# A change to a kernel

A Trainium2 kernel in Tile. Each change is traced through the code before it is run; then its result is given, and at the end why.

## The inputs

From the reference program:

~~~python
D_MODEL = 2048
BATCH = 1
SEQ = 256
DEPTH = 1
HEAD_DIM = 64
A_Q_HEADS = 12
A_KV_HEADS = 4
A_GROUP = A_Q_HEADS // A_KV_HEADS
WINDOW = 128
BLOCK = 128
B_HEADS = 12
C_HEADS = 4
C_HEAD_DIM = 128
MEM_TOKENS = 256
N_BRANCHES = 3
A_WIDTH = A_Q_HEADS * HEAD_DIM
A_KV_WIDTH = A_KV_HEADS * HEAD_DIM
B_WIDTH = B_HEADS * HEAD_DIM
C_WIDTH = C_HEADS * C_HEAD_DIM
EPS = 1e-6
NEG = -1e30
IN_SIZES = (A_WIDTH, A_KV_WIDTH, A_KV_WIDTH, A_WIDTH,
            B_WIDTH, B_WIDTH, B_WIDTH, B_WIDTH, B_HEADS,
            C_WIDTH, C_WIDTH,
            N_BRANCHES * D_MODEL)
IN_WIDTH = sum(IN_SIZES)
IN_OFFSETS = tuple(int(o) for o in np.cumsum(IN_SIZES)[:-1])
N_MEM = 256
CONV_WIDTH = D_MODEL // 2
CONV_K = 3
HG_HEADS = 8
HG_KEY_DIM = 128
HG_VAL_DIM = D_MODEL // 2 // HG_HEADS
HG_FWIDTH = HG_HEADS * HG_KEY_DIM
HG_VWIDTH = HG_HEADS * HG_VAL_DIM
HG_CHUNK = 64
LOG_TINY = 1e-30
MEM_HEADS = 4
MEM_HEAD_DIM = D_MODEL // 2 // MEM_HEADS
BRANCH_WIDTH = D_MODEL // 2
def setup_inputs(seed=0):
    out = dict(first_inputs(seed))
    for name, value in second_inputs(seed + 1).items():
        if name != "x":
            out[name + "_2"] = value
    return out
def setup_inputs(seed=0):
    import zlib
    import numpy as np
    out = dict(_drawn_inputs(seed))
    spreads = {}
    factors = {'norm_gain': 6.48,
     'mem_norm_gain': 8.0,
     'q_gain_a': 8.0,
     'k_gain_a': 8.0,
     'sinks_a': 54.904,
     'q_gain_b': 8.0,
     'k_gain_b': 8.0,
     'q_gain_c': 8.0,
     'k_gain_c': 8.0,
     'hg_norm_w_2': 200.0,
     'norm_mix_post_2': 104.276,
     'norm_mem_2': 200.0,
     'norm_ffn_pre_2': 77.742,
     'norm_ffn_post_2': 165.503,
     'conv_ffn_b_2': 200.0,
     'conv_mix_w_2': 4.508,
     'norm_mix_pre_2': 8.0,
     'mem_2': 2.878,
     'w_mem_kv_2': 2.872}
    for name, (base, spread) in spreads.items():
        noise = np.random.default_rng([zlib.crc32(name.encode()), seed]).standard_normal(out[name].shape)
        drawn = base * np.exp(spread * noise) if base else spread * noise
        out[name] = __import__('jax').numpy.asarray(drawn.astype(out[name].dtype))
    for name, factor in factors.items():
        out[name] = (out[name] * factor).astype(out[name].dtype)
    return out
~~~

## The kernel

This version passes the check below. Parts that the changes do not touch are left out, as marked.

~~~python
from contextlib import ExitStack
import concourse.bass as bass
import concourse.tile as tile
from concourse import mybir
from concourse._compat import with_exitstack
from concourse.masks import make_identity
F32 = mybir.dt.float32
F32R = mybir.dt.float32r
BF16 = mybir.dt.bfloat16
I8 = mybir.dt.int8
U8 = mybir.dt.uint8
AF = mybir.ActivationFunctionType
ALU = mybir.AluOpType
AX = mybir.AxisListType
P = 128
S = 256
D = 2048
NP = 8
KP = 4
UC = 256
EPS = 1e-6
NEG = -1e30
FFN = 5632
LN2_60 = 41.58883083359672
TWO_60 = float(2 ** 60)
class Kern:
    TAGS = {"h": 16, "m": 16, "ya": 8, "yb": 8, "ym": 8, "z": 8, "w": 5, "s": 3, "pt": 2, "e": 4}
    BANKS = {"u": 3, "m": 1, "a": 2, "b": 1, "o": 1}
    BOOST = 1500
    def __init__(self, ctx, tc):
        self.tc = tc
        self.nc = tc.nc
        pool = lambda name, **kw: ctx.enter_context(tc.tile_pool(name=name, bufs=1, **kw))
        self.cp = pool("const")
        self.wp = pool("weights")
        self.hp = pool("acts")
        self.pp = pool("psum", space=bass.MemoryType.PSUM)
        self.n = 0
        self.now = 0
        self.jobs = []
        self.exps = True
    def const(self, shape, dt=F32, name="c"):
        self.n += 1
        return self.cp.tile(shape, dt, name=f"{name}{self.n}", tag=f"{name}{self.n}")
    def t(self, tag, dt=F32, shape=None):
        self.n += 1
        return self.hp.tile(shape or [P, 2, S], dt, name=f"{tag}{self.n}", tag=tag,
                            bufs=self.TAGS[tag])
    def of(self, tag):
        return lambda dt=F32: self.t(tag, dt)
    def w(self):
        return self.t("w")
    def e(self, shape=None):
        return self.t("e", shape=shape or [P, S])
    def small(self, cols, name="sm", bufs=6, p=P):
        self.n += 1
        return self.hp.tile([p, cols], F32, name=f"{name}{self.n}", tag=name, bufs=bufs)
    def stat(self):
        return self.small(2, "st", 12)
    def ps(self, tag, shape=None):
        self.n += 1
        return self.pp.tile(shape or [P, 2, S], F32, name=f"{tag}{self.n}", tag=tag,
                            bufs=self.BANKS[tag])
    def first(self):
        return self.tc.high_priority(offset=self.BOOST)
    def exp_ln(self):
        self.tc.keep_in_program_order(
            self.nc.scalar.preload_act_table_set("natural_log_exp_and_others"))
    def sigmoid(self, out, x):
        with self.first():
            self.nc.scalar.activation(out, x, AF.Sigmoid)
            if self.jobs or self.exps:
                self.exp_ln()
    def start(self, gen, delay=0):
        job = [self.now + delay, gen]
        self.jobs.append(job)
        if delay == 0:
            self.step(job)
        return job
    def step(self, job):
        while True:
            try:
                wait = next(job[1])
            except StopIteration:
                self.jobs.remove(job)
                return
            if wait:
                job[0] = self.now + wait
                return
    def tick(self):
        self.now += 1
        for job in list(self.jobs):
            if job[0] <= self.now:
                self.step(job)
    def finish(self, jobs=None):
        while any(j in self.jobs for j in (list(self.jobs) if jobs is None else jobs)):
            self.tick()
    def piece(self, srcs, nk, cols):
        nc = self.nc
        self.n += 1
        raw = self.wp.tile([P, KP, UC], F32, name=f"raw{self.n}", tag="raw", bufs=4)[:, :nk, :cols]
        wh = self.wp.tile([P, KP, UC], F32R, name=f"wh{self.n}", tag="wh", bufs=4)[:, :nk, :cols]
        wl = self.wp.tile([P, KP, UC], F32R, name=f"wl{self.n}", tag="wl", bufs=4)[:, :nk, :cols]
        with self.first():
            for c0, src in srcs:
                n = src.shape[2]
                nc.sync.dma_start(out=raw[:, :, c0:c0 + n], in_=src)
            nc.scalar.copy(wh, raw)
            nc.vector.tensor_tensor(wl, raw, wh.bitcast(F32), op=ALU.subtract)
        return wh, wl
    def unit(self, W, kt, c0, acts, tok=False, perm=None, cols=UC, before=None):
        nc = self.nc
        ps = self.ps("u")
        first, made = True, 0
        for k0 in range(0, kt, KP):
            nk = min(KP, kt - k0)
            if perm is None:
                srcs = [(0, W[:, k0:k0 + nk, c0:c0 + cols])]
            else:
                srcs = [(d, W[:, k0:k0 + nk, s:s + n]) for d, s, n in perm]
            wh, wl = self.piece(srcs, nk, cols)
            order = [(m, j) for m in range(2 if cols > P else 1) for j in range(nk)]
            if before is not None:
                order.sort(key=lambda mj: mj[1] // 2)
            for m, j in order:
                kk = k0 + j
                if before is not None and m == 0 and j % 2 == 0:
                    while made < min(kk // 2 + 2, kt // 2):
                        before(made)
                        made += 1
                xh = acts[kk // 2][0][:, kk % 2, :]
                xl = acts[kk // 2][1][:, kk % 2, :]
                last = k0 + nk == kt and (m, j) == order[-1]
                if tok:
                    out = ps[:, m, :cols]
                    ts = slice(m * P, (m + 1) * P)
                    ops = ((xh[:, ts], wh[:, j, :]), (xh[:, ts], wl[:, j, :]),
                           (xl[:, ts], wh[:, j, :]))
                else:
                    n = min(P, cols)
                    out = ps[:n, m, :]
                    ms = slice(m * P, m * P + n)
                    ops = ((wh[:, j, ms], xh), (wh[:, j, ms], xl), (wl[:, j, ms], xh))
                for i, (a, b) in enumerate(ops):
                    nc.tensor.matmul(out, lhsT=a, rhs=b, start=first, stop=last and i == 2,
                                     skip_group_check=True)
                    first = False
            if k0 + nk < kt:
                self.tick()
        return ps
    def split(self, src, alloc):
        hi, lo = alloc(F32R), alloc(F32R)
        with self.first():
            self.nc.scalar.copy(hi, src)
            self.nc.vector.tensor_tensor(lo, src, hi.bitcast(F32), op=ALU.subtract)
        return hi, lo
    def rsqrt(self, out, ms):
        t = self.stat() if out.shape[-1] <= 4 else self.t("w", shape=list(out.shape))
        self.nc.scalar.activation(out, ms, AF.Ln, bias=self.eps[:out.shape[0]])
        self.nc.vector.tensor_scalar(t, ms, EPS, None, op0=ALU.add)
        self.rsqrt_end(out, t)
    def rsqrt_end(self, out, t):
        nc = self.nc
        nc.scalar.activation(out, out, AF.Exp, scale=-0.5)
        nc.vector.tensor_tensor(t, t, out, op=ALU.mult)
        nc.vector.scalar_tensor_tensor(t, t, -0.5, out, op0=ALU.mult, op1=ALU.mult)
        nc.vector.scalar_tensor_tensor(out, t, 1.5, out, op0=ALU.add, op1=ALU.mult)
    def rs_of(self, ss):
        nc = self.nc
        with self.first():
            ms, rs = self.stat(), self.small(2, "rs", 6)
            nc.vector.tensor_reduce(ms, ss.rearrange("p (t c) -> p t c", t=2), axis=AX.X,
                                    op=ALU.add)
            nc.scalar.activation(rs, ms, AF.Ln, bias=self.eps, scale=1.0 / D)
            nc.vector.tensor_scalar(ms, ms, 1.0 / D, EPS, op0=ALU.mult, op1=ALU.add)
            self.rsqrt_end(rs, ms)
        return rs
    def squares(self, ss, x, c):
        for t in range(2):
            self.n += 1
            junk = self.hp.tile([P, UC], BF16, name=f"junk{self.n}", tag="junk", bufs=1)
            self.nc.scalar.activation(junk, x[:, t, :], AF.Square,
                                      accum_out=ss[:, t * NP + c:t * NP + c + 1])
    def sums(self):
        return self.small(2 * NP, "ss", 3)
    def load_rows(self, src, alloc, eng):
        nat = []
        for c in range(NP):
            x = alloc()
            eng.dma_start(out=x, in_=src[:, :, c * UC:(c + 1) * UC])
            nat.append(x)
        return nat
    def turned(self, x, c, gain, alloc):
        nc = self.nc
        tp = self.ps("boaa"[c % 4])
        for f in range(2):
            for t in range(2):
                nc.tensor.transpose(tp[:, f, t * P:(t + 1) * P], x[:, t, f * P:(f + 1) * P],
                                    self.ident)
        hi, lo = alloc(F32R), alloc(F32R)
        with self.first():
            for f in range(2):
                gc = gain[:, 2 * c + f:2 * c + f + 1]
                nc.scalar.mul(hi[:, f, :], tp[:, f, :], gc)
                nc.vector.scalar_tensor_tensor(lo[:, f, :], tp[:, f, :], gc,
                                               hi[:, f, :].bitcast(F32), op0=ALU.mult,
                                               op1=ALU.subtract)
        return hi, lo
    def normed(self, nat, rs, gain, allocs, out):
        for c, x in enumerate(nat):
            for t in range(2):
                self.nc.vector.tensor_scalar(x[:, t, :], x[:, t, :], rs[:, t:t + 1], None,
                                             op0=ALU.mult)
            yield 1
            out.append(self.turned(x, c, gain, allocs[c % len(allocs)]))
    def spread(self, rs, RS):
        nc = self.nc
        ps = self.ps("m", [P, S])
        for t in range(2):
            dg = self.e([P, P])
            nc.vector.tensor_scalar(dg, self.ident, rs[:, t:t + 1], None, op0=ALU.mult)
            nc.tensor.matmul(ps[:, t * P:(t + 1) * P], lhsT=self.ones, rhs=dg, start=True,
                             stop=True)
        nc.vector.tensor_copy(RS, ps)
    def head_norm(self, ps, ones, gain, tag, scale=None):
        nc = self.nc
        out = self.t(tag)
        def job():
            src = ps
            if scale is not None:
                src = self.w()
                nc.vector.tensor_tensor(src, ps, scale, op=ALU.mult)
            with self.first():
                sq = self.w()
                nc.scalar.activation(sq, src, AF.Square)
            yield 2
            ms = self.ps("m")
            nc.tensor.matmul(ms.rearrange("p a b -> p (a b)"), lhsT=ones,
                             rhs=sq.rearrange("p a b -> p (a b)"), start=True, stop=True)
            with self.first():
                r = self.w()
                self.rsqrt(r, ms)
                nc.vector.scalar_tensor_tensor(out, src, gain, r, op0=ALU.mult, op1=ALU.mult)
        self.start(job())
        self.tick()
        return out
    def gated(self, out_ps, sz, hi, lo):
        nc = self.nc
        y = self.e(list(sz.shape))
        nc.vector.tensor_tensor(y, out_ps, sz, op=ALU.mult)
        nc.scalar.copy(hi, y)
        nc.vector.tensor_tensor(lo, y, hi.bitcast(F32), op=ALU.subtract)
    def silu(self, ps, tag):
        nc = self.nc
        out = self.t(tag)
        with self.first():
            sg = self.w()
            self.sigmoid(sg, ps)
            nc.vector.tensor_tensor(out, ps, sg, op=ALU.mult)
        self.tick()
        return out
    def copied(self, ps, tag, scale=None):
        out = self.t(tag)
        with self.first():
            if scale is None:
                self.nc.scalar.copy(out, ps)
            elif isinstance(scale, float):
                self.nc.scalar.mul(out, ps, scale)
            else:
                for t in range(2):
                    self.nc.scalar.mul(out[:, t, :], ps[:, t, :], scale[:, t:t + 1])
        self.tick()
        return out
    def windowed_pt(self, s):
        nc = self.nc
        tp = self.ps("b", [P, 3 * P])
        for i in range(3):
            nc.tensor.transpose(tp[:, i * P:(i + 1) * P], s[:, i * P:(i + 1) * P], self.ident)
        pt = self.t("pt", shape=[P, 3 * P])
        nc.vector.tensor_copy(pt, tp)
        return pt
    def softmax(self, sc):
# ... lines 283 to 295 left out
    def full_pt(self, p):
        nc = self.nc
        tp = self.ps("b")
        for k in range(2):
            for t in range(2):
                nc.tensor.transpose(tp[:, k, t * P:(t + 1) * P], p[:, t, k * P:(k + 1) * P],
                                    self.ident)
        pt = self.t("pt")
        nc.vector.tensor_copy(pt, tp)
        return pt
@with_exitstack
def body(ctx, tc, ins, out, dbg=None):
    nc = tc.nc
    K = Kern(ctx, tc)
    ctx.enter_context(tc.manual_schedule(engines={mybir.EngineType.PE}))
    a = ins
    col = lambda t, i: t[:, i:i + 1]
    kview = lambda w: w.rearrange("(k p) n -> p k n", p=P)
    tok = lambda v: v[0].rearrange("(t p) d -> p t d", p=P)
    rows = lambda v: v.rearrange("o (r c) -> (o r) c", c=P)
    rows3 = lambda v: v.rearrange("o j (r c) -> (o j r) c", c=P)
    nc.scalar.preload_act_table_set("natural_log_exp_and_others")
    K.eps = K.const([P, 1], name="eps")
    nc.vector.memset(K.eps, EPS)
    K.ident = K.const([P, P], name="ident")
    with tc.high_priority():
        make_identity(nc, K.ident)
    def columns(parts, name, eng, bank="b"):
        raw = K.e([P, P])
        n = 0
        for src in parts:
            nr, w = src.shape
            for i in range(P // w):
                eng.dma_start(out=raw[n:n + nr, i * w:(i + 1) * w], in_=src)
            n += nr
        tp = K.ps(bank, [P, P])
        nc.tensor.transpose(tp[:, :n], raw[:n, :], K.ident[:n, :n])
        res = K.const([P, n], name=name)
        nc.vector.tensor_copy(res, tp[:, :n])
        return res
    g_mem = columns([rows(a["mem_norm_gain"])], "v0", nc.sync)
    ones = K.ones = K.const([P, P], name="ones")
    nc.vector.memset(ones, 1.0)
    ones_h = K.const([P, P], name="onesh")
    nc.vector.memset(ones_h, 1.0 / P)
    ones_b = K.const([P, P], name="onesb")
    nc.vector.memset(ones_b, 0.0)
    for i in range(2):
        nc.vector.memset(ones_b[i * 64:(i + 1) * 64, i * 64:(i + 1) * 64], 1.0 / 64)
    w_in = kview(a["w_in"][0])
    wm = kview(a["w_mem_kv"][0])
    mem = K.load_rows(tok(a["mem"]), K.of("ya"), nc.scalar)
    memh = []
    ss = K.sums()
    def turn_mem(c):
        memh.append(K.turned(mem[c], c, g_mem, K.of("m")))
        K.squares(ss, mem[c], c)
    mk_ps = [K.unit(wm, 16, 0, memh, before=turn_mem)]
    rs_mem = K.rs_of(ss)
    RSm = K.small(S, "RS", 1)
    xn = K.load_rows(tok(a["x"]), K.of("ym"), nc.sync)
    v1 = columns([rows(a["norm_gain"]), rows(a["norm_mix_pre_2"]), rows(a["norm_mem_2"]),
                  rows(a["norm_ffn_pre_2"]), rows(a["hg_lower_bounds_2"]), rows(a["hg_norm_w_2"]),
                  a["q_gain_a"], a["k_gain_a"], a["q_gain_b"], a["k_gain_b"], a["q_gain_c"],
                  a["k_gain_c"], rows3(a["conv_mix_w_2"])], "v1", nc.gpsimd)
    g_x, g_mix, g_mem2, g_ffn = [v1[:, 16 * i:16 * i + 16] for i in range(4)]
    lbT, hgw, hgain, conv_mix = v1[:, 64:72], v1[:, 72:80], v1[:, 80:86], v1[:, 86:110]
    ssx = K.sums()
    for c in range(NP):
        K.squares(ssx, xn[c], c)
    rs_x = K.rs_of(ssx)
    K.spread(rs_mem, RSm)
    RSb = RSm.unsqueeze(1).broadcast_to([P, 2, S])
    hx = []
    x_job = K.start(K.normed(xn, rs_x, g_x, [K.of("h")], hx), 1)
    mk = [K.head_norm(mk_ps[0], ones_h, col(hgain, 5), "ym", RSb)]
    mk.append(K.head_norm(K.unit(wm, 16, UC, memh), ones_h, col(hgain, 5), "ym", RSb))
    mv = [K.copied(K.unit(wm, 16, 512 + c * UC, memh, tok=True), "ym", rs_mem) for c in range(2)]
    K.finish([x_job])
    hg_q = K.const([P, 3], name="hgq")
    for i, f in enumerate((0.125, 0.125, float(P ** -0.5))):
        nc.vector.tensor_scalar(col(hg_q, i), col(hgain, 2 * i), f, None, op0=ALU.mult)
    sinks = K.const([P, 12], name="sink")
    nc.gpsimd.dma_start(out=sinks, in_=a["sinks_a"][0].partition_broadcast(P))
    bfor = K.const([12, 1], name="bfor")
    nc.gpsimd.dma_start(out=bfor, in_=a["b_forget"].rearrange("o h -> h o"))
    cw = a["conv_ffn_w_2"]
    v2 = columns([rows(cw[:, 0, :]), rows(cw[:, 1, :])], "v2", nc.gpsimd)
    v3 = columns([rows(cw[:, 2, :]), rows(a["conv_ffn_b_2"])], "v3", nc.gpsimd)
    yh = {}
    def causal_probs(s, nm, dx):
        den = K.stat()
        for t, sl in ((0, slice(0, P)), (1, slice(P, 3 * P))):
            nc.scalar.activation(s[:, sl], s[:, sl], AF.Exp, bias=nm[:, t:t + 1],
                                 accum_out=den[:, t:t + 1])
        if dx is not None:
            e = K.stat()
            nc.scalar.activation(e, nm, AF.Exp, bias=dx)
            nc.vector.tensor_tensor(den, den, e, op=ALU.add)
        r = K.stat()
        nc.vector.reciprocal(r, den)
        for t, sl in ((0, slice(0, P)), (1, slice(P, 3 * P))):
            nc.vector.tensor_scalar(s[:, sl], s[:, sl], r[:, t:t + 1], None, op0=ALU.mult)
    def causal_pv(h, pt, pv, vpad):
        nc.tensor.matmul(pv, lhsT=vpad[:, 0, :], rhs=pt[:, :S], start=h % 2 == 0, stop=False,
                         skip_group_check=True)
        nc.tensor.matmul(pv[:, P:], lhsT=vpad[:, 1, :], rhs=pt[:, S:], start=False,
                         stop=h % 2 == 1, skip_group_check=True)
    def scores(sc, q, k):
        nc.tensor.matmul(sc[:, :P], lhsT=q[:, :P], rhs=k[:, :P], start=True, stop=True)
        nc.tensor.matmul(sc[:, P:], lhsT=q[:, P:], rhs=k, start=True, stop=True)
    def gate_y(pv, u, sz, name):
        if u % 2 == 0:
            yh.setdefault(name, []).append((K.t("y" + name, F32R), K.t("y" + name, F32R)))
        hi, lo = yh[name][-1]
        K.gated(pv, sz[u // 2][:, u % 2, :], hi[:, u % 2, :], lo[:, u % 2, :])
    vpads = []
    for i in range(2):
        t = K.t("yb", shape=[P, 2, 2, P])
        nc.gpsimd.memset(t, 0.0)
        vpads += [t[:, 0], t[:, 1]]
    def pad_v(h, src, c0):
        half = h % 2
        t = vpads[(h // 2 % 2) * 2 + half]
        nc.gpsimd.tensor_copy(t[:, :, half * 64:half * 64 + 64], src[:, :, c0:c0 + 64])
        return t
    OB = 2048
    ps = K.unit(w_in, 16, 5120, hx, cols=12)
    z = K.e([12, S])
    nc.scalar.activation(z, ps[:12, 0, :], AF.Identity, bias=bfor)
    def neg_log1p_exp(out, x):
        nc.scalar.activation(out, x, AF.Exp, scale=-1.0)
        nc.scalar.activation(out, out, AF.Ln, bias=1.0)
    az = K.e([12, S])
    nc.vector.scalar_tensor_tensor(az, z, -1.0, z, op0=ALU.mult, op1=ALU.max)
    neg_log1p_exp(az, az)
    lf = K.e([12, S])
    nc.vector.scalar_tensor_tensor(lf, z, 0.0, az, op0=ALU.min, op1=ALU.subtract)
    cum = K.e([12, S])
    one12 = K.e([12, S])
    nc.vector.memset(one12, 1.0)
    nc.vector.tensor_tensor_scan(cum, one12, lf, 0.0, op0=ALU.mult, op1=ALU.add)
    cT = K.const([P, 2, 12], name="cT")
    scratch = tc.dram_tile([12, S], F32, name="cum_scratch")
    nc.gpsimd.dma_start(out=scratch, in_=cum)
    def turn_cum():
        yield 4
        cT_ps = K.ps("b", [P, 2, 12])
        for t in range(2):
            nc.tensor.transpose(cT_ps[:, t, :], cum[:, t * P:(t + 1) * P], K.ident[:12, :12])
        nc.vector.tensor_copy(cT, cT_ps)
    K.start(turn_cum())
    qb, kb, vb, zb = [], [], [], []
    for c in range(3):
        qb.append(K.head_norm(K.unit(w_in, 16, OB + c * UC, hx), ones_b, col(hg_q, 1), "m"))
        kb.append(K.head_norm(K.unit(w_in, 16, OB + 768 + c * UC, hx), ones_b, col(hgain, 3), "m"))
        vb.append(K.copied(K.unit(w_in, 16, OB + 1536 + c * UC, hx, tok=True), "m"))
    pvs = {}
    def head_b(h):
        u = h // 2
        cb = K.e()
        nc.gpsimd.dma_start(out=cb, in_=scratch[h].partition_broadcast(P))
        vp = pad_v(h, vb[h // 4], (h % 4) * 64)
        yield 1
        sl = slice(h % 2 * 64, h % 2 * 64 + 64)
        sc = K.ps("a", [P, 3 * P])
        scores(sc, qb[u // 2][sl, u % 2, :], kb[u // 2][sl, u % 2, :])
        s = K.t("s", shape=[P, 3 * P])
        nc.vector.scalar_tensor_tensor(s[:, :P], sc[:, :P], cT[:, 0, h:h + 1], cb[:, :P],
                                       op0=ALU.add, op1=ALU.subtract)
        nc.vector.scalar_tensor_tensor(s[:, P:], sc[:, P:], cT[:, 1, h:h + 1], cb,
                                       op0=ALU.add, op1=ALU.subtract)
        for b in (0, 2):
            nc.gpsimd.affine_select(out=s[:, b * P:(b + 1) * P], in_=s[:, b * P:(b + 1) * P],
                                    pattern=[[-1, P]], compare_op=ALU.is_ge, fill=NEG, base=0,
                                    channel_multiplier=1)
# ... lines 472 to 474 left out
        causal_probs(s, nm, None)
        yield PROBS
        pt = K.windowed_pt(s)
        yield 2
        if h % 2 == 0:
            pvs["b"] = K.ps("o", [P, S])
# ... lines 481 to 483 left out
    PROBS = 4
    for c in range(3):
        zb.append(K.silu(K.unit(w_in, 16, OB + 2304 + c * UC, hx), "z"))
        if c == 0:
            jobs_b = [K.start(head_b(h), 1 + 2 * h) for h in range(12)]
    tiles = [(6 * (t // 3) + t % 3, 6 * (t // 3) + t % 3 + 3) for t in range(6)]
    where = {}
    qa = []
    for c in range(3):
        perm = []
        for m in range(2):
            for i in range(2):
                hd = tiles[2 * c + m][i]
                where[hd] = (c, m, i)
                perm.append((m * P + i * 64, hd * 64, 64))
        qa.append(K.head_norm(K.unit(w_in, 16, 0, hx, perm=perm), ones_b, col(hg_q, 0), "m"))
    ka = K.head_norm(K.unit(w_in, 16, 768, hx), ones_b, col(hgain, 1), "m")
    va = K.copied(K.unit(w_in, 16, 1024, hx, tok=True), "m")
    K.finish(jobs_b)
    rel = K.t("ya", shape=[P, 2, P])
    nc.gpsimd.iota(rel, pattern=[[-P, 2], [-1, P]], base=P, channel_multiplier=1,
                   allow_small_or_imprecise_dtypes=True)
    def head_a(h):
# ... lines 507 to 510 left out
        bias = K.e([P, 2, P])
        nc.gpsimd.tensor_scalar(bias, rel, -slope, None, op0=ALU.mult)
        nc.gpsimd.affine_select(out=bias[:, 0, :], in_=bias[:, 0, :], pattern=[[1, P]],
                                compare_op=ALU.is_gt, fill=NEG, base=0, channel_multiplier=-1)
        nc.gpsimd.affine_select(out=bias[:, 1, :], in_=bias[:, 1, :], pattern=[[-1, P]],
                                compare_op=ALU.is_ge, fill=NEG, base=0, channel_multiplier=1)
        vp = pad_v(h, va, kv * 64)
        yield 1
        sl = slice(half * 64, half * 64 + 64)
        sc = K.ps("a", [P, 3 * P])
        scores(sc, qa[c][sl, m, :], ka[sl, kv // 2, :])
        s = K.t("s", shape=[P, 3 * P])
        mx = K.stat()
        nc.vector.tensor_tensor(s[:, :P], sc[:, :P], bias[:, 1, :], op=ALU.add)
# ... lines 525 to 530 left out
        causal_probs(s, nm, sinks[:, h:h + 1])
        yield PROBS
        pt = K.windowed_pt(s)
        yield 2
        if h % 2 == 0:
            pvs["a"] = K.ps("o", [P, S])
# ... lines 537 to 539 left out
    def head_c(h):
        q, k = qc[h // 2][:, h % 2, :], mk[h // 2][:, h % 2, :]
        sc = K.ps("a")
        for t in range(2):
            nc.tensor.matmul(sc[:, t, :], lhsT=q[:, t * P:(t + 1) * P], rhs=k, start=True,
                             stop=True)
        p = K.softmax(sc)
        yield PROBS
        pt = K.full_pt(p)
        yield 2
        pv = K.ps("o", [P, S])
        for kt in range(2):
            nc.tensor.matmul(pv, lhsT=mv[h // 2][:, kt, (h % 2) * P:(h % 2 + 1) * P],
                             rhs=pt[:, kt, :], start=kt == 0, stop=kt == 1)
        gate_y(pv, h, zc, "m")
    za = []
    for c in range(3):
        za.append(K.silu(K.unit(w_in, 16, 1280 + c * UC, hx), "z"))
        if c == 0:
            jobs = [K.start(head_a(h), 1 + 2 * h) for h in range(12)]
    qc = [K.head_norm(K.unit(w_in, 16, 5132 + c * UC, hx), ones_h, col(hg_q, 2), "m")
          for c in range(2)]
    zc = [K.silu(K.unit(w_in, 16, 5644 + c * UC, hx), "z") for c in range(2)]
    left = max([j[0] for j in K.jobs] + [K.now]) - K.now
    jobs += [K.start(head_c(h), left + 1 + 2 * h) for h in range(4)]
    def merge(gates, branches, hx, jobs):
        merged = []
        def gate(i, c):
            W, c0 = gates[i]
            g = K.unit(W, 16, c0 + c * UC, hx)
            sg = K.w()
            K.sigmoid(sg, g)
            K.tick()
            return sg
        K.exps = False
        for c in range(NP):
            acc = None
            if c == 0:
                sgs = [gate(i, c) for i in range(3)]
                K.finish(jobs)
            for i, (Wb, kt, ys) in enumerate(branches):
                sg = sgs[i] if c == 0 else gate(i, c)
                u = K.unit(Wb, kt, c * UC, ys())
                with K.first():
                    if acc is None:
                        acc = K.w()
                        nc.vector.tensor_tensor(acc, u, sg, op=ALU.mult)
                    else:
                        nc.vector.tensor_tensor(sg, u, sg, op=ALU.mult)
                        nc.vector.tensor_tensor(acc, acc, sg, op=ALU.add)
                K.tick()
            merged.append(K.split(acc, K.of("m")))
        K.exps = True
        K.exp_ln()
        return merged
    merged = merge([(w_in, 6156 + D * i) for i in range(3)],
                   [(kview(a["w_branch_a"][0]), 6, lambda: yh["a"]),
                    (kview(a["w_branch_b"][0]), 6, lambda: yh["b"]),
                    (kview(a["w_branch_c"][0]), 4, lambda: yh["m"])], hx, jobs)
    taps = [v2[:, :44], v2[:, 44:], v3[:, :44]]
    conv_b = v3[:, 44:]
    nat = K.load_rows(tok(a["mem_2"]), K.of("h"), nc.scalar)
    ss = K.sums()
    for c in range(NP):
        K.squares(ss, nat[c], c)
    mem2h = []
    mem_job = K.start(K.normed(nat, K.rs_of(ss), g_mem2, [K.of("ya"), K.of("ym")], mem2h), 8)
    wo = kview(a["w_out"][0])
    x1 = tc.dram_tile([P, 2, D], F32, name="x1_scratch")
    ss = K.sums()
    nat = []
    for c in range(NP):
        cs = slice(c * UC, (c + 1) * UC)
        xr = K.w()
        nc.scalar.dma_start(out=xr, in_=tok(a["x"])[:, :, cs])
        ps = K.unit(wo, 16, c * UC, merged, tok=True)
        y = K.t("yb")
        with K.first():
            nc.vector.tensor_tensor(y, ps, xr, op=ALU.add)
        nc.gpsimd.dma_start(out=x1[:, :, cs], in_=y)
        K.squares(ss, y, c)
        nat.append(y)
        K.tick()
    K.finish([mem_job])
    w2 = kview(a["w_in_2"][0])
    wm2 = kview(a["w_mem_kv_2"][0])
    hx = []
    x_job = K.start(K.normed(nat, K.rs_of(ss), g_mix, [K.of("h")], hx), 6)
    mk2 = [K.copied(K.unit(wm2, 16, c * UC, mem2h), "m") for c in range(4)]
    mv2 = [K.copied(K.unit(wm2, 16, 1024 + c * UC, mem2h, tok=True), "m") for c in range(4)]
    K.finish([x_job])
    lb = K.const([P, 8], name="lb")
    t0 = K.const([P, 8], name="lbt")
    nc.vector.tensor_tensor(t0, lbT, lbT, op=ALU.subtract)
    nc.scalar.activation(t0, t0, AF.Exp)
    nc.vector.reciprocal(lb, t0)
    nc.vector.tensor_tensor(t0, t0, lb, op=ALU.mult)
    nc.vector.tensor_tensor(lb, t0, t0, op=ALU.subtract)
    nc.vector.tensor_scalar(lb, lb, 0.0, 1.0, op0=ALU.max, op1=ALU.min)
    oml = K.const([P, 8], name="oml")
    nc.vector.tensor_scalar(oml, lb, -1.0, 1.0, op0=ALU.mult, op1=ALU.add)
    llb = K.const([P, 8], name="llb")
    nc.vector.tensor_scalar(llb, lb, 1e-30, None, op0=ALU.add)
    nc.scalar.activation(llb, llb, AF.Ln, scale=TWO_60)
    nc.vector.tensor_scalar(llb, llb, LN2_60, None, op0=ALU.subtract)
    l1m = K.const([P, 8], name="l1m")
    nc.vector.tensor_scalar(l1m, oml, 2.0 ** -63, None, op0=ALU.max)
    nc.scalar.activation(l1m, l1m, AF.Ln)
# ... lines 648 to 650 left out
    for L in levels[1:] + (0,):
        m8 = K.const([P, P], I8, name="mask")
        nc.gpsimd.memset(mt, 1.0)
        if L == 0:
# ... lines 655 to 677 left out
    OF, OQ, OV, OG = 4096, 3072, 5120, 6144
    def forget(f_ps, c):
        az, ls, lf = K.w(), K.w(), K.w()
        kk, b = K.t("z"), K.t("z")
# ... lines 682 to 684 left out
        nc.vector.tensor_tensor(kk, ls, f_ps, op=ALU.subtract)
# ... lines 686 to 700 left out
    def hgrn(c, b, q, kk, v, sgate, hi, lo):
        for j in range(2):
# ... lines 703 to 711 left out
            def scaled(i):
                L = levels[i]
# ... lines 714 to 740 left out
            def level(i):
                L = levels[i]
# ... lines 743 to 795 left out
        hi, lo = K.t("yb", F32R), K.t("yb", F32R)
        yb2.append((hi, lo))
        last = max([j[0] for j in hg_jobs if j in K.jobs] + [K.now]) - K.now
# ... lines 799 to 801 left out
    def chain(gen):
        running.append(gen)
        while running[0] is not gen:
            yield 1
        yield from gen
        running.pop(0)
    def conv3(src, dst, taps, bias):
        if bias is None:
            nc.scalar.mul(dst, src, taps[2])
        else:
            nc.scalar.activation(dst, src, AF.Identity, scale=taps[2], bias=bias)
        for d, w in ((1, taps[1]), (2, taps[0])):
            nc.vector.scalar_tensor_tensor(dst[:, d:], src[:, :S - d], w, dst[:, d:],
                                           op0=ALU.mult, op1=ALU.add)
# ... lines 816 to 862 left out
    merged = merge([(w2, 8192 + D * i) for i in range(3)],
                   [(kview(wb2[0]), 8, lambda: ya2), (kview(wb2[1]), 8, lambda: yb2),
                    (kview(wb2[2]), 8, lambda: ym2)], hx, jobs)
    def post_gain(src, cs):
        t = K.e()
        nc.gpsimd.dma_start(out=t, in_=src[0, cs].partition_broadcast(P))
        return t.unsqueeze(1).broadcast_to([P, 2, UC])
    wo2 = kview(a["w_out_2"][0])
    K.exp_ln()
    ss = K.sums()
# ... lines 873 to 879 left out
        ps = K.unit(wo2, 16, c * UC, merged, tok=True)
# ... lines 881 to 887 left out
    ss = K.sums()
    hx = []
    def residual(c):
        y = mix[c]
        with K.first():
            for t in range(2):
                nc.vector.scalar_tensor_tensor(y[:, t, :], y[:, t, :], rs[:, t:t + 1],
                                               x1r[c][:, t, :], op0=ALU.mult, op1=ALU.add)
        hx.append(K.turned(y, c, g_ffn, K.of("h")))
        K.squares(ss, y, c)
        nc.gpsimd.dma_start(out=x2[:, :, c * UC:(c + 1) * UC], in_=y)
    wu = kview(a["w_ffn_up_2"][0])
    RS = K.small(S, "RS", 1)
    RSb = RS.unsqueeze(1).broadcast_to([P, 2, S])
# ... lines 902 to 926 left out
    ss = K.sums()
# ... lines 928 to 932 left out
        ps = K.unit(wd, FFN // P, c * UC, act, tok=True)
# ... lines 934 to 945 left out
_INS = ["x", "mem", "norm_gain", "mem_norm_gain", "w_in", "b_forget", "q_gain_a", "k_gain_a",
# ... lines 947 to 951 left out
def kernel(**inputs):
# ... lines 953 to 957 left out
    for name in _INS:
        arr = _np.ascontiguousarray(inputs[name])
        arrays[f"in_{name}"] = arr
        args[name] = nc.dram_tensor(f"in_{name}", arr.shape, F32, kind="ExternalInput").ap()
    out = nc.dram_tensor("out_0", (1, S, D), F32, kind="ExternalOutput").ap()
# ... lines 963 to 967 left out
~~~

## The check

Each version is built for the chip and then run in the instruction-level simulator with its race detector on. The run must end, and the outputs must be finite and agree with the reference within bounds. A version can fail by a data race, a semaphore race, a deadlock, NaN or inf, wrong values, a read of memory that it has not written, or a refusal by the build. The simulator fills memory that was never written with NaN and refuses most reads of bytes that still belong to an earlier tile. Tile gives a tile its slot at its first write; tiles of one tag take their slots in the order in which the code first writes them, while other ready work may be reordered; a deadlock over slots is found when the kernel is built. The race detector takes semaphore waits and drains, with what follows from them, as order. Queue order serves between TensorE's matmuls and transposes, except in the row-tile case below; on another engine it does not order a compute instruction's write after an earlier compute instruction's read, whatever the distance. It also counts as data races, when nothing orders them, two engines on one PSUM bank and 32-partition quadrant, reads included; two matmuls from different row tiles of one tiling mode into one bank and quadrant; and two Pool instructions in which different Q7 cores both read or both write the same 16 partitions, the cores being counted from each operand's start partition. A wait on an engine's compute instruction covers its earlier compute instructions. Most reads of SBUF or PSUM bytes last written under another tensor's name are refused, padding included.

## Change 1, to the kernel above

~~~diff
--- before.py
+++ after.py
@@ -1,4 +1,4 @@
-from contextlib import ExitStack
+from contextlib import ExitStack, contextmanager
 import concourse.bass as bass
 import concourse.tile as tile
 from concourse import mybir
@@ -61,11 +61,23 @@
         self.n += 1
         return self.pp.tile(shape or [P, 2, S], F32, name=f"{tag}{self.n}", tag=tag,
                             bufs=self.BANKS[tag])
-    def first(self):
-        return self.tc.high_priority(offset=self.BOOST)
+    def first(self, boost=1):
+        return self.tc.high_priority(offset=int(boost * self.BOOST))
     def exp_ln(self):
         self.tc.keep_in_program_order(
             self.nc.scalar.preload_act_table_set("natural_log_exp_and_others"))
+    @contextmanager
+    def in_order(self, engines):
+        traced = self.nc.cur_bb.bb.instructions
+        n = len(traced)
+        yield
+        for eng in engines:
+            mine = [i for i in traced[n:] if i.engine == eng]
+            for a, b in zip(mine, mine[1:]):
+                self.tc.add_manual_dep(
+                    b, a.name,
+                    mybir.DependencyInfo(mybir.DependencyClass.NoSync, mybir.DependencyReason.DATA),
+                    reason="in_order")
     def sigmoid(self, out, x):
         with self.first():
             self.nc.scalar.activation(out, x, AF.Sigmoid)
@@ -108,10 +120,11 @@
             nc.scalar.copy(wh, raw)
             nc.vector.tensor_tensor(wl, raw, wh.bitcast(F32), op=ALU.subtract)
         return wh, wl
-    def unit(self, W, kt, c0, acts, tok=False, perm=None, cols=UC, before=None):
+    def unit(self, W, kt, c0, acts, tok=False, perm=None, cols=UC, before=None,
+             ahead=2):
         nc = self.nc
         ps = self.ps("u")
-        first, made = True, 0
+        first, made = True, len(acts)
         for k0 in range(0, kt, KP):
             nk = min(KP, kt - k0)
             if perm is None:
@@ -119,30 +132,26 @@
             else:
                 srcs = [(d, W[:, k0:k0 + nk, s:s + n]) for d, s, n in perm]
             wh, wl = self.piece(srcs, nk, cols)
-            order = [(m, j) for m in range(2 if cols > P else 1) for j in range(nk)]
-            if before is not None:
-                order.sort(key=lambda mj: mj[1] // 2)
-            for m, j in order:
-                kk = k0 + j
-                if before is not None and m == 0 and j % 2 == 0:
-                    while made < min(kk // 2 + 2, kt // 2):
+            step = nk if before is None else 2
+            for j0 in range(0, nk, step):
+                js = range(j0, min(nk, j0 + step))
+                if before is not None:
+                    while made < min((k0 + j0) // 2 + ahead, kt // 2):
                         before(made)
                         made += 1
-                xh = acts[kk // 2][0][:, kk % 2, :]
-                xl = acts[kk // 2][1][:, kk % 2, :]
-                last = k0 + nk == kt and (m, j) == order[-1]
-                if tok:
-                    out = ps[:, m, :cols]
-                    ts = slice(m * P, (m + 1) * P)
-                    ops = ((xh[:, ts], wh[:, j, :]), (xh[:, ts], wl[:, j, :]),
-                           (xl[:, ts], wh[:, j, :]))
-                else:
-                    n = min(P, cols)
-                    out = ps[:n, m, :]
-                    ms = slice(m * P, m * P + n)
-                    ops = ((wh[:, j, ms], xh), (wh[:, j, ms], xl), (wl[:, j, ms], xh))
-                for i, (a, b) in enumerate(ops):
-                    nc.tensor.matmul(out, lhsT=a, rhs=b, start=first, stop=last and i == 2,
+                order = [(m, j, part) for low in range(2) for m in range(2 if cols > P else 1)
+                         for j in js for part in ((2,) if low else (0, 1))]
+                for m, j, part in order:
+                    kk = k0 + j
+                    x = acts[kk // 2][part == 1][:, kk % 2, :]
+                    w = wl if part == 2 else wh
+                    if tok:
+                        out, a, b = ps[:, m, :cols], x[:, m * P:(m + 1) * P], w[:, j, :]
+                    else:
+                        n = min(P, cols)
+                        out, a, b = ps[:n, m, :], w[:, j, m * P:m * P + n], x
+                    nc.tensor.matmul(out, lhsT=a, rhs=b, start=first,
+                                     stop=kk == kt - 1 and (m, j, part) == order[-1],
                                      skip_group_check=True)
                     first = False
             if k0 + nk < kt:
@@ -178,7 +187,7 @@
     def squares(self, ss, x, c):
         for t in range(2):
             self.n += 1
-            junk = self.hp.tile([P, UC], BF16, name=f"junk{self.n}", tag="junk", bufs=1)
+            junk = self.hp.tile([P, UC], BF16, name=f"junk{self.n}", tag="junk", bufs=2)
             self.nc.scalar.activation(junk, x[:, t, :], AF.Square,
                                       accum_out=ss[:, t * NP + c:t * NP + c + 1])
     def sums(self):
@@ -190,7 +199,7 @@
             eng.dma_start(out=x, in_=src[:, :, c * UC:(c + 1) * UC])
             nat.append(x)
         return nat
-    def turned(self, x, c, gain, alloc):
+    def turned(self, x, c, gain, alloc, boost=1):
         nc = self.nc
         tp = self.ps("boaa"[c % 4])
         for f in range(2):
@@ -198,11 +207,12 @@
                 nc.tensor.transpose(tp[:, f, t * P:(t + 1) * P], x[:, t, f * P:(f + 1) * P],
                                     self.ident)
         hi, lo = alloc(F32R), alloc(F32R)
-        with self.first():
+        with self.first(boost):
+            gcs = [gain[:, 2 * c + f:2 * c + f + 1] for f in range(2)]
             for f in range(2):
-                gc = gain[:, 2 * c + f:2 * c + f + 1]
-                nc.scalar.mul(hi[:, f, :], tp[:, f, :], gc)
-                nc.vector.scalar_tensor_tensor(lo[:, f, :], tp[:, f, :], gc,
+                nc.scalar.mul(hi[:, f, :], tp[:, f, :], gcs[f])
+            for f in range(2):
+                nc.vector.scalar_tensor_tensor(lo[:, f, :], tp[:, f, :], gcs[f],
                                                hi[:, f, :].bitcast(F32), op0=ALU.mult,
                                                op1=ALU.subtract)
         return hi, lo
@@ -320,20 +330,24 @@
     K.ident = K.const([P, P], name="ident")
     with tc.high_priority():
         make_identity(nc, K.ident)
-    def columns(parts, name, eng, bank="b"):
-        raw = K.e([P, P])
+    def columns(parts, name, eng, bank="b", tag="e"):
+        raw = K.t(tag, shape=[P, P])
+        n = sum(src.shape[0] for src in parts)
+        res = K.const([P, n], name=name)
         n = 0
         for src in parts:
             nr, w = src.shape
             for i in range(P // w):
                 eng.dma_start(out=raw[n:n + nr, i * w:(i + 1) * w], in_=src)
             n += nr
-        tp = K.ps(bank, [P, P])
-        nc.tensor.transpose(tp[:, :n], raw[:n, :], K.ident[:n, :n])
-        res = K.const([P, n], name=name)
-        nc.vector.tensor_copy(res, tp[:, :n])
-        return res
-    g_mem = columns([rows(a["mem_norm_gain"])], "v0", nc.sync)
+        def turn():
+            tp = K.ps(bank, [P, P])
+            nc.tensor.transpose(tp[:, :n], raw[:n, :], K.ident[:n, :n])
+            nc.vector.tensor_copy(res, tp[:, :n])
+        return res, turn
+    with tc.high_priority(offset=2 * K.BOOST):
+        g_mem, turn = columns([rows(a["mem_norm_gain"])], "v0", nc.scalar, "m")
+        turn()
     ones = K.ones = K.const([P, P], name="ones")
     nc.vector.memset(ones, 1.0)
     ones_h = K.const([P, P], name="onesh")
@@ -344,34 +358,61 @@
         nc.vector.memset(ones_b[i * 64:(i + 1) * 64, i * 64:(i + 1) * 64], 1.0 / 64)
     w_in = kview(a["w_in"][0])
     wm = kview(a["w_mem_kv"][0])
-    mem = K.load_rows(tok(a["mem"]), K.of("ya"), nc.scalar)
+    mem = []
+    def load_mem():
+        with K.first():
+            mem.append(K.t("ya"))
+            nc.sync.dma_start(out=mem[-1], in_=tok(a["mem"])[:, :, UC * len(mem) - UC:UC * len(mem)])
     memh = []
-    ss = K.sums()
     def turn_mem(c):
-        memh.append(K.turned(mem[c], c, g_mem, K.of("m")))
-        K.squares(ss, mem[c], c)
-    mk_ps = [K.unit(wm, 16, 0, memh, before=turn_mem)]
-    rs_mem = K.rs_of(ss)
-    RSm = K.small(S, "RS", 1)
+        while len(mem) < min(NP, c + 2):
+            load_mem()
+        memh.append(K.turned(mem[c], c, g_mem, K.of("m"), 2))
+    def raw_keys(ps):
+        t = K.w()
+        with K.first():
+            nc.scalar.copy(t, ps)
+        return t
+    ENG = mybir.EngineType
+    load_mem()
+    with K.in_order([ENG.Activation, ENG.DVE]):
+        turn_mem(0)
+        turn_mem(1)
+        mk_ps = K.unit(wm, 16, 0, memh, before=turn_mem, ahead=4)
+    mk = [raw_keys(mk_ps)]
+    last = [i for i in nc.cur_bb.bb.instructions if i.engine == ENG.Activation][-1]
     xn = K.load_rows(tok(a["x"]), K.of("ym"), nc.sync)
-    v1 = columns([rows(a["norm_gain"]), rows(a["norm_mix_pre_2"]), rows(a["norm_mem_2"]),
+    v1, turn_v1 = columns([rows(a["norm_gain"]), rows(a["norm_mix_pre_2"]), rows(a["norm_mem_2"]),
                   rows(a["norm_ffn_pre_2"]), rows(a["hg_lower_bounds_2"]), rows(a["hg_norm_w_2"]),
                   a["q_gain_a"], a["k_gain_a"], a["q_gain_b"], a["k_gain_b"], a["q_gain_c"],
                   a["k_gain_c"], rows3(a["conv_mix_w_2"])], "v1", nc.gpsimd)
     g_x, g_mix, g_mem2, g_ffn = [v1[:, 16 * i:16 * i + 16] for i in range(4)]
     lbT, hgw, hgain, conv_mix = v1[:, 64:72], v1[:, 72:80], v1[:, 80:86], v1[:, 86:110]
-    ssx = K.sums()
-    for c in range(NP):
-        K.squares(ssx, xn[c], c)
-    rs_x = K.rs_of(ssx)
-    K.spread(rs_mem, RSm)
-    RSb = RSm.unsqueeze(1).broadcast_to([P, 2, S])
     hx = []
-    x_job = K.start(K.normed(xn, rs_x, g_x, [K.of("h")], hx), 1)
-    mk = [K.head_norm(mk_ps[0], ones_h, col(hgain, 5), "ym", RSb)]
-    mk.append(K.head_norm(K.unit(wm, 16, UC, memh), ones_h, col(hgain, 5), "ym", RSb))
-    mv = [K.copied(K.unit(wm, 16, 512 + c * UC, memh, tok=True), "ym", rs_mem) for c in range(2)]
-    K.finish([x_job])
+    rs_of = {}
+    def first_norms():
+        ss = K.sums()
+        for c in range(NP):
+            with K.first(0.92), tc.issue_after(last):
+                K.squares(ss, xn[c], c)
+            if c % 4 == 3:
+                yield 1
+        turn_v1()
+        K.start(K.normed(xn, K.rs_of(ss), g_x, [K.of("h")], hx), 3)
+        ss = K.sums()
+        for c in range(NP):
+            K.squares(ss, mem[c], c)
+            if c % 3 == 2:
+                yield 1
+        rs_of["mem"] = K.rs_of(ss)
+    K.start(first_norms())
+    mk.append(raw_keys(K.unit(wm, 16, UC, memh)))
+    mv_ps = []
+    for c in range(2):
+        mv_ps.append(K.unit(wm, 16, 512 + c * UC, memh, tok=True))
+        K.tick()
+    mv = [K.copied(ps, "ym", rs_of["mem"]) for ps in mv_ps]
+    K.finish()
     hg_q = K.const([P, 3], name="hgq")
     for i, f in enumerate((0.125, 0.125, float(P ** -0.5))):
         nc.vector.tensor_scalar(col(hg_q, i), col(hgain, 2 * i), f, None, op0=ALU.mult)
@@ -380,8 +421,9 @@
     bfor = K.const([12, 1], name="bfor")
     nc.gpsimd.dma_start(out=bfor, in_=a["b_forget"].rearrange("o h -> h o"))
     cw = a["conv_ffn_w_2"]
-    v2 = columns([rows(cw[:, 0, :]), rows(cw[:, 1, :])], "v2", nc.gpsimd)
-    v3 = columns([rows(cw[:, 2, :]), rows(a["conv_ffn_b_2"])], "v3", nc.gpsimd)
+    v2, turn_v2 = columns([rows(cw[:, 0, :]), rows(cw[:, 1, :])], "v2", nc.gpsimd, tag="ya")
+    v3, turn_v3 = columns([rows(cw[:, 2, :]), rows(a["conv_ffn_b_2"])], "v3", nc.gpsimd,
+                          tag="ya")
     yh = {}
     def causal_probs(s, nm, dx):
         den = K.stat()
@@ -420,7 +462,12 @@
         nc.gpsimd.tensor_copy(t[:, :, half * 64:half * 64 + 64], src[:, :, c0:c0 + 64])
         return t
     OB = 2048
+    RSm = K.small(S, "RS", 1)
+    K.spread(rs_of["mem"], RSm)
+    for t in mk:
+        nc.vector.tensor_tensor(t, t, RSm.unsqueeze(1).broadcast_to([P, 2, S]), op=ALU.mult)
     ps = K.unit(w_in, 16, 5120, hx, cols=12)
+    mk = [K.head_norm(t, ones_h, col(hgain, 5), "ym") for t in mk]
     z = K.e([12, S])
     nc.scalar.activation(z, ps[:12, 0, :], AF.Identity, bias=bfor)
     def neg_log1p_exp(out, x):
@@ -444,6 +491,10 @@
         for t in range(2):
             nc.tensor.transpose(cT_ps[:, t, :], cum[:, t * P:(t + 1) * P], K.ident[:12, :12])
         nc.vector.tensor_copy(cT, cT_ps)
+        yield 2
+        turn_v2()
+        yield 2
+        turn_v3()
     K.start(turn_cum())
     qb, kb, vb, zb = [], [], [], []
     for c in range(3):
~~~

### Trace

1. Hunks in order.
   - Import of `contextmanager`; `first(boost)`; new `in_order`, which adds NoSync edges.
   - `unit`: `ahead`, `made = len(acts)`, matmul order regrouped into one `u` bank.
   - `squares`: `junk` goes from 1 to 2 slots.
   - `turned`: both `hi` halves before both `lo` halves.
   - `columns`: `res` made early, the transpose deferred to `turn`, raw tag selectable; `v0` now uses bank `m` and the scalar queue.
   - Memory rows load one by one (`ya`); `raw_keys` copies go to `w`; squares and norms move into job `first_norms`; mv banks are held in `mv_ps`.
   - `v2`/`v3` raws go to `ya`.
   - `RSm`, its spread and the key norms move past `K.finish()`; `turn_v2` and `turn_v3` join `turn_cum`.

2. `unit` arithmetic. For non-tok, part 0 gives (wh, xh), part 1 gives (wh, xl) since `acts[..][part == 1]` picks index 1, and part 2 gives (wl, xh). For tok they are (xh, wh), (xl, wh), (xh, wl). These are the same three products as before. With cols=12, n=12 and the m range is 1, so `w[:, j, 0:12]` writes `ps[:12, 0, :]`. Reads stay inside that.

3. Flags. Is the bank cleared twice? `first` is true only for the very first matmul, and the tile [P,2,256] fp32 is 2048 bytes, one bank. The Trainium skill's PSUM page says a first_mm clears the bits of the whole bank on the quadrants written, and later matmuls overwrite where the bit is clear. So m=1 overwrites first and then adds. Stop: for kt=16 at full width (cols=UC) the last group has `order[-1]` = (1, 3, 2), kk=15; for kt=6 it has k0=4, nk=2, j=1, kk=5. Exactly one stop in each.

4. `before` with `ahead=4`. `memh` has 2 entries, so made=2. k0=0, j0=0: made<4 turns 2 and 3. j0=2: bound 5, turns 4. k0=4: bounds 6 and 7 turn 5 and 6. k0=8: bound 8 turns 7. k0=12: bound min(10, 8), none. Acts 0..7 exist before use. `turn_mem(0)` extends `mem` to 2, and `turn_mem(7)` stops at 8. After the append, the slice is 256·len−256 to 256·len, the right chunk. For `residual` starting on an empty `hx`, made=0 and ahead=2 repeat the old bound; its call is left out.

5. Can `in_order` form a cycle? Its edges make each ACT and DVE instruction follow its traced predecessor, and PE is already in code order. Code order itself must be feasible: turned 0..3 use b, o, a, a; turned 4 uses b after turned 0 was evacuated by earlier lines. `wh`/`wl` have 4 slots and a unit makes 4 pieces. `m` holds 8·2=16. No slot needs a later instruction.

6. Can a NoSync edge hide a real dependency? Adjacent ACT instructions write `hi` halves or a `wh`; adjacent DVE ones write `lo` halves or a `wl`. None reads its neighbour's output. For `issue_after(last)`, `last` is the `raw_keys` copy into `w`; the squares read `xn` and write `junk` and `ss`. Disjoint. `last` is read in `first_norms`, whose squares of `xn` finish before any later rebinding.

7. `turned` with both engines reading one bank: `hi` reads `tp` on ACT and `lo` on DVE. A collision would need both at once; each `lo[f]` follows `hi[f]`, but `lo[0]` against `hi[1]` has no data edge. Tile's bank tracking orders that pair, so it closes.

8. Ticks. After the first unit now=3. `K.start(first_norms())` squares x 0..3, due 4. Tick 4: x 4..7. Tick 5: `turn_v1`, x statistics, `normed` due 8, mem squares 0..2. Tick 6: 3..5. Tick 7, inside the first mv unit: 6, 7 and `rs_of["mem"]`. Ticks 8 and 9: `normed` scales x0, then turns it. Tick 10: x1 turned. Ticks 11 to 13: 2..4. Tick 14: 5. Ticks 15 and 16, in the copies: 6 and 7. So `rs_of["mem"]` exists at `K.copied`.

9. Who writes `v1` before `g_x` is read? `turn_v1` at tick 5 copies 110 columns: 64+8+8+6+24=110, equal to the slices' end. `turned` reads `g_x` from tick 9, and `hg_q` comes after finish. The closure's `n` is the final row count, and `raw[:n, :]` is fully loaded; 64-wide gains are loaded twice across. `v2` and `v3` cover 88 rows each.

10. `ym`: xn takes 8. The mv copies need two slots; x0 and x1 were turned at ticks 9 and 10, earlier in code. mk norms take two more after finish. `u` has 3 banks: two are held by `mv_ps`, and the earlier ones are copied by `raw_keys`. No circle.

11. `w`, 5 slots. mk0, mk1, then sq0, sq1; tick T+2 runs job 0: r0 takes the fifth and t0 is the sixth tile. Does it wait for ever? t0 is written after the Ln. The mean matmul that feeds the Ln is sq0's last reader, so sq0's slot returns to the free pool before t0. mk0 need not be free. r1 and t1 then have sq1, r0, t0 or mk0 released by earlier lines. Closed, given slots come from the free pool.

12. `ya`: mem's 8 are freed after their transposes and squares, all traced before `v2` and `v3` raws. Those are read in `turn_cum` at +6 and +8, during the B units, ahead of `rel` and `yh["a"]`. Then `rel` plus six `yh["a"]` tiles is 7 of 8. Bank `b` is copied out by each user. `v0` in bank `m` is copied out before `spread`.

13. Moved `RSm`: `spread` writes it from `rs_of["mem"]` and K.ones, then `tensor_tensor(t, t, ...)` scales each mk in place with equal input and output patterns, legal SBUF on DVE. The norm then sees the same scaled values as before. The later `RS` reuses the slot after the reads.

14. Space: only `junk` grows, 512 bytes. Visible bytes: 131072 (h, m, ya, yb, ym, z) + 10240 + 6144 (s at 2048 each, assumed since softmax is left out) + 4096 + 4096 + 49152 = 204800. Printed constants and gains are near 3700; masks about 900 by an assumed count; RS 1024, junk 1024, small stats near 960. That is about 212400 of about 212800. Left-out tiles decide the exact total, so it cannot be formed. This is a remaining risk, not a finding.

15. Weighing. No fault follows from the printed lines. The riskiest new access is t0 in `w` while both raw keys stay live, closed by sq0's release at the mean matmul in step 11. The residual doubt is the 512 bytes of step 14 and the builder's handling of the manual edges. The forecast is a pass.

Verdict before the run: it passes the check (chance of passing: 82 in 100).

### Result

The version passed the check.

## Why change 1 passed

A near version deadlocked:

~~~text
DeadlockException: Deadlock detected!
Tile h900_9336 (needed by I-9337, InstDMACopy from kernel.py::199) is waiting for a slot of tag 'h' of pool 'acts' (bufs=16); all of that tag's slots are held by h105_601, h106_602, h109_644, h110_645, h113_687, h114_688, h117_730, h118_731, h122_774, h123_775, h126_817, h127_818, h130_860, h131_861, h134_903, h135_904.
Tile e165_1042 (needed by I-1043, InstTensorScalarPtr from kernel.py::479) is waiting for a slot of tag 'e' of pool 'acts' (bufs=4); all of that tag's slots are held by e141_923, e143_927, e163_1036, e164_1038.
[cut]
~~~

From that version to this one:

~~~diff
--- before.py
+++ after.py
@@ -63,5 +63,5 @@
                             bufs=self.BANKS[tag])
     def first(self, boost=1):
-        return self.tc.high_priority(offset=boost * self.BOOST)
+        return self.tc.high_priority(offset=int(boost * self.BOOST))
     def exp_ln(self):
         self.tc.keep_in_program_order(
@@ -331,6 +331,6 @@
     with tc.high_priority():
         make_identity(nc, K.ident)
-    def columns(parts, name, eng, bank="b"):
-        raw = K.e([P, P])
+    def columns(parts, name, eng, bank="b", tag="e"):
+        raw = K.t(tag, shape=[P, P])
         n = sum(src.shape[0] for src in parts)
         res = K.const([P, n], name=name)
@@ -394,10 +394,10 @@
         ss = K.sums()
         for c in range(NP):
-            with K.first(), tc.issue_after(last):
+            with K.first(0.92), tc.issue_after(last):
                 K.squares(ss, xn[c], c)
             if c % 4 == 3:
                 yield 1
         turn_v1()
-        K.start(K.normed(xn, K.rs_of(ss), g_x, [K.of("h")], hx), 1)
+        K.start(K.normed(xn, K.rs_of(ss), g_x, [K.of("h")], hx), 3)
         ss = K.sums()
         for c in range(NP):
@@ -422,6 +422,7 @@
     nc.gpsimd.dma_start(out=bfor, in_=a["b_forget"].rearrange("o h -> h o"))
     cw = a["conv_ffn_w_2"]
-    v2, turn_v2 = columns([rows(cw[:, 0, :]), rows(cw[:, 1, :])], "v2", nc.gpsimd)
-    v3, turn_v3 = columns([rows(cw[:, 2, :]), rows(a["conv_ffn_b_2"])], "v3", nc.gpsimd)
+    v2, turn_v2 = columns([rows(cw[:, 0, :]), rows(cw[:, 1, :])], "v2", nc.gpsimd, tag="ya")
+    v3, turn_v3 = columns([rows(cw[:, 2, :]), rows(a["conv_ffn_b_2"])], "v3", nc.gpsimd,
+                          tag="ya")
     yh = {}
     def causal_probs(s, nm, dx):
@@ -491,5 +492,7 @@
             nc.tensor.transpose(cT_ps[:, t, :], cum[:, t * P:(t + 1) * P], K.ident[:12, :12])
         nc.vector.tensor_copy(cT, cT_ps)
+        yield 2
         turn_v2()
+        yield 2
         turn_v3()
     K.start(turn_cum())
~~~

The place where this could most easily have broken is tag `e`, with 4 slots. `columns` now loads its raw tile at once but transposes it only in `turn`. For `v2` and `v3` that happens inside `turn_cum`, after the transposes of `cum`.

In the near version both raws came from `K.e`. The message's four `e` holders fit them (`e141_923`, `e143_927`), then `z` and `az` (`e163_1036`, `e164_1038`). The waiter `e165_1042`, at `kernel.py::479`, is `lf` (counted back from line 491, where the diff's last hunk starts), written by `nc.vector.scalar_tensor_tensor(lf, z, 0.0, az, ...)`. `lf` is also the last reader of `z` and `az`. The raws leave only after PE, kept in program order by `manual_schedule`, has transposed `cum`, and `cum` needs `lf`. That is a circle. The `h` line is likely downstream.

Here `tag="ya"` moves both raws to 8 slots whose `mem` tiles have their transposes and squares traced earlier. `e` then serves `z`, `az`, `lf` and `one12`, and `cum`, first written by the scan after the memset of `one12`, takes a slot after `lf` has read `z` and `az`. Before change 1, `columns` transposed and copied immediately, so the raws were free by then.

The rule fits the check's slot text and the message: a tile waits for a slot until one of the holders has had its last use. Moving only the tag, without the two added yields, the 0.92 boost and the longer delay of `normed`, was not run.

On a chip. No chip run of this version is shown, and a pass in the simulator leaves that open.

The trace in hindsight. Step 12 came nearest to the deciding fact: the raws take `ya` slots freed by `mem` and are read at +6 and +8, before `rel`. It never counted tag `e` over `z`, `az`, `lf`, `cum` and `one12`, the count that broke the near version. Step 15 named `w` as the riskiest; step 11's count there holds.

Recounted and right: the ticks of step 8, 110 columns, 204800 bytes, about 212400 of about 212800. Steps 4 (`residual`), 12 (six `yh["a"]` tiles) and 14 (`s` size, masks, small stats) rest partly on left-out lines or estimates. The pass settles that space sufficed and that the builder accepted the manual edges.

To carry over. When a change loads a tile at once but defers its last reader to a later job, count that tag's slots over every tile first written in between, and check whether the deferred reader sits, in TensorE program order, behind something those tiles must produce.
